# A change to a kernel

A Trainium2 kernel in raw Bass. Each change is traced through the code before it is run; then its result is given, and at the end why.

## The inputs

From the reference program:

~~~python
D_MODEL = 2048
BATCH = 1
SEQ = 256
DEPTH = 1
HEAD_DIM = 64
ATTN_HEADS = D_MODEL // 128
KV_HEADS = ATTN_HEADS // 4
Q_DIM = ATTN_HEADS * HEAD_DIM
KV_DIM = KV_HEADS * HEAD_DIM
WINDOW = 128
ATTN_BLOCK = 128
ROPE_THETA = 10000.0
D_INNER = D_MODEL
SSM_HEAD_DIM = 64
SSM_HEADS = D_INNER // SSM_HEAD_DIM
SSM_GROUPS = 4
D_STATE = 128
CONV_WIDTH = 4
CHUNK = 128
CONV_DIM = D_INNER + 2 * SSM_GROUPS * D_STATE
FFN_HIDDEN = -(-(8 * D_MODEL) // (3 * 256)) * 256
PLE_DIM = 256
IN_DIM = Q_DIM + 2 * KV_DIM + D_INNER + CONV_DIM + SSM_HEADS + 2 * D_MODEL
NORM_EPS = 1e-6
SSM_NORM_EPS = 1e-5
ATTN_WIDTH = D_MODEL // 2
N_Q_HEADS = ATTN_WIDTH // HEAD_DIM
N_KV_HEADS = N_Q_HEADS // 4
GQA_GROUP = N_Q_HEADS // N_KV_HEADS
N_BRANCH = 3
CMP_LEN = 32
CMP_STRIDE = 16
CMP_OVERLAP = CMP_LEN // CMP_STRIDE
SLC_LEN = 64
SLC_TOPK = 16
WINDOW_2 = 512
Q_BLOCK = 64
CONV_CHANNELS = D_MODEL - ATTN_WIDTH
CONV_TAPS = 31
D_MIX = ATTN_WIDTH + CONV_CHANNELS
FFN_CONV_TAPS = 3
def setup_inputs(seed=0):
    out = dict(first_inputs(seed))
    for name, value in second_inputs(seed + 1).items():
        if name != "x":
            out[name + "_2"] = value
    return out
def setup_inputs(seed=0):
    import zlib
    import numpy as np
    out = dict(_drawn_inputs(seed))
    spreads = {}
    factors = {'conv_b': 3.386,
     'd_skip': 3.203,
     'sinks': 7.612,
     'g_ple': 6.527,
     'mix_norm_g_2': 5.321,
     'cmp_pos_2': 2.846,
     'conv_b_2': 20.484,
     'conv_ln_g_2': 18.064,
     'conv_ln_b_2': 37.871,
     'ffn_norm_g_2': 3.89,
     'ffn_conv_b_2': 22.066,
     'final_norm_g_2': 22.075}
    for name, (base, spread) in spreads.items():
        noise = np.random.default_rng([zlib.crc32(name.encode()), seed]).standard_normal(out[name].shape)
        drawn = base * np.exp(spread * noise) if base else spread * noise
        out[name] = __import__('jax').numpy.asarray(drawn.astype(out[name].dtype))
    for name, factor in factors.items():
        out[name] = (out[name] * factor).astype(out[name].dtype)
    return out
~~~

## The kernel

This version passes the check below. Parts that the changes do not touch are left out, as marked.

~~~python
from collections import deque
import numpy as np
import concourse.bass as bass
from concourse import mybir
F32 = mybir.dt.float32
F32R = mybir.dt.float32r
I32 = mybir.dt.int32
ALU = mybir.AluOpType
ACT = mybir.ActivationFunctionType
AXX = mybir.AxisListType.X
P = 128
T = 256
D = 2048
KD = D // P
FFN = 5632
NEG = -1e30
NSUB = 4
NRAW = 6
NHL = 4
LEAD = 3
LAG = 1
MATS = ["ident", "rot", "dup0", "dup1", "rdup0", "rdup1", "triu", "negT", "ones", "anti"]
VECS = [("g_mix", 16), ("cw", 96), ("cb", 24), ("g_ssd", 16), ("dsk", 16), ("g_ffn", 16), ("g_ple", 16),
        ("g_fin", 16), ("gm2", 16), ("cw2", 248), ("cb2", 8), ("lng", 8), ("lnb", 8), ("gf2", 16),
        ("fcw", 264), ("fcb", 88), ("gfin2", 16), ("invf", 1)]
VOFF = {}
_o = 0
for _n, _w in VECS:
    VOFF[_n] = (_o, _w)
    _o += _w
NVEC = _o
class Queues:
    def __init__(self, sems):
        self.sems = sems
        self.q = {k: [] for k in ("pe", "act", "dve", "pool", "sp")}
        self.count = {k: 0 for k in sems}
        self.seen = {}
    def put(self, eng, fn, waits, inc=None, by=1):
        for w in waits:
            if w is None:
                continue
            name, value = w
            if self.seen.get((eng, name), 0) >= value:
                continue
            self.seen[(eng, name)] = value
            self.q[eng].append(("wait", self.sems[name], value))
        if inc is None:
            self.q[eng].append(("op", fn, None, 0))
            return None
        self.count[inc] += by
        self.q[eng].append(("op", fn, self.sems[inc], by))
        return (inc, self.count[inc])
    def run(self, eng, e):
        for item in self.q[eng]:
            if item[0] == "wait":
                e.wait_ge(item[1], item[2])
            else:
                _, fn, sem, by = item
                ins = fn(e)
                if sem is not None:
                    ins.then_inc(sem, by)
class Side:
    def __init__(self):
        self.todo, self.live, self.width = deque(), [], 1
    def extend(self, gens):
        self.todo.extend(gens)
    def step(self):
        while self.todo and len(self.live) < self.width:
            if isinstance(self.todo[0], int):
                if self.live:
                    break
                self.width = self.todo.popleft()
            else:
                self.live.append(self.todo.popleft())
        for g in list(self.live):
            if next(g, "end") == "end":
                self.live.remove(g)
    def drain(self):
        while self.todo or self.live:
            self.step()
class Acts:
    def __init__(self, tensor, base, n):
        self.t, self.base, self.n = tensor, base, n
        self.ready = [None] * n
        self.read = None
    def hi(self, k):
        return self.t[:, self.base + k, 0:T]
    def lo(self, k):
        return self.t[:, self.base + k, T:2 * T]
def hybrid_block_kernel(nc, a, out):
    names = ["pe", "act", "dve", "pool"]
    sems = {n: nc.alloc_semaphore(f"s_{n}") for n in names}
    for i in range(NRAW):
        sems[f"w{i}"] = nc.alloc_semaphore(f"s_w{i}")
    for n in ("cm", "mk", "p1", "p2", "cv", "row", "pos", "x0", "x1", "x2", "x3", "c33", "ohc", "rel", "bmw", "bmr", "p", "w1k", "w1v", "w2c", "out"):
        sems[n] = nc.alloc_semaphore(f"s_d_{n}")
    Q = Queues(sems)
    BASE = 16512
    top = [BASE]
    def place(name, shape, dt=F32, at=None):
        n = 4
        for s in shape[1:]:
            n *= s
        if at is None:
            at = top[0]
            top[0] += (n + 31) // 32 * 32
        return nc.alloc_sbuf_tensor_at(name, shape, dt, offset=at)
    RAW = [place(f"raw{i}", [P, NSUB, 256]) for i in range(NRAW)]
    WH = [place(f"wh{i}", [P, NSUB, 256], F32R) for i in range(NHL)]
    WL = [place(f"wl{i}", [P, NSUB, 256], F32R) for i in range(NHL)]
# ... lines 111 to 116 left out
    H = place("H", [P, 16, T])
    M9 = place("M9", [P, len(MATS), P])
    CV = place("CV", [P, NVEC])
    RB = [place("RB0", [P, T + 2]), place("RB1", [P, T + 2])]
    SQA = place("SQA", [P, 2, T])
    at_z = top[0]
    Z = [place("Z0", [P, 2, 286]), place("Z1", [P, 2, 286])]
    TA = place("TA", [P, 2, T])
    TB = place("TB", [P, 2, T])
    TC = place("TC", [P, 2, T])
    ROW = place("ROW", [P, 80])
    NAT = place("NAT", [P, 8, 2, 32])
    at_nat = top[0] - 2048
    W2 = nc.alloc_sbuf_tensor_at("W2C", [64, 2, 64], F32, offset=at_nat)
    GAT = nc.alloc_sbuf_tensor_at("GAT", [P, 2, 48], F32, offset=at_nat + 1024)
    CBI = place("CBI", [P, 30, 16])
    SM = place("SM", [P, 64])
    G12 = place("G12", [P, 16])
    assert top[0] <= 229368, top[0]
    XS = place("XS", [P, 16, T], at=at_ch)
    MG = place("MG", [P, 16, T], at=at_ch + 16384)
    QT = place("QT", [P, 8, T], at=at_ch + 16384)
    KDU = place("KDU", [P, 4, T], at=at_ch + 24576)
    VN = place("VN", [P, 2, T], at=at_ch + 28672)
    KT1 = place("KT1", [P, 2, T], at=at_ch + 30720)
    sc = at_big + 16384
    BCT = place("BCT", [P, 8, T], at=sc)
    COS = place("COS", [P, T], at=sc + 8192)
    SIN = place("SIN", [P, T], at=sc + 9216)
# ... lines 146 to 148 left out
    RO = place("RO", [P, 2, 2, T], at=sc + 18432)
    PI = place("PI", [P, T], I32, at=sc + 22528)
    XD = place("XD", [P, 2, 512], at=sc + 8192)
    XDS = place("XDS", [P, 512], at=sc + 12288)
    STG = place("STG", [P, 512], at=sc + 14336)
    BNC = place("BNC", [P, 3, P], at=sc + 16384)
    DEC = [place(f"DEC{i}", [P, 4, P], at=sc + 17920 + 2048 * i) for i in range(2)]
    CXE = [place(f"CXE{i}", [P, 4, P], at=sc + 22016 + 2048 * i) for i in range(2)]
    ECS = place("ECS", [P, 4, P], at=sc + 26112)
    C33 = place("C33", [33, 400], at=at_big)
    OHC = place("OHC", [33, 3840], at=sc + 12288)
    RV = place("RV", [16, 384], at=at_big + 2048)
    BM = place("BM", [P, 16, T], at=at_ch)
# ... lines 162 to 165 left out
    VC = place("VC", [15, T], at=bg + 4096)
    KDC = place("KDC", [P, 4, 15], at=bg + 5120)
    SX2 = [place("SX2a", [P, 2, 384], at=bg + 5376), place("SX2b", [P, 2, 384], at=at_z)]
    PT2 = [place("PT2a", [P, 2, 384], at=bg + 8448), place("PT2b", [P, 2, 384], at=at_z + 4576)]
    SCM = [place("SCMa", [P, 2, 2, 15], at=bg + 11520), place("SCMb", [P, 2, 2, 15], at=at_z + 3072)]
    BLK = place("BLK", [P, 32, 30], at=bg + 5376)
    KTC = place("KTC", [P, 2, T], at=bg + 9216)
    PSC = place("PSC", [P, 2, 32], at=bg + 11264)
    GCM = place("GCM", [64, 60], at=bg + 11776)
    GTM = place("GTM", [64, 60], at=bg + 12032)
    W1 = [place("W1K", [P, 32, 64], at=at_ah), place("W1V", [P, 32, 64], at=at_ah + 8192)]
    BMR = place("BMR", [P, 16, T], at=at_ah + 16384)
    CC = [place(f"CC{i}", [P, T], at=at_ah + (8 + i) * 2048 + 1024) for i in range(8)]
    PPT = place("PPT", [P, 2, T], at=at_ch)
    PHL = place("PHL", [P, 2, 512], F32R, at=at_ch + 2048)
    PR = place("PR", [P, 16, T], at=at_ch + 8192)
    PS = nc.alloc_psum_tensor("PS", [P, 8, 512], F32)
    scratch = nc.dram_tensor("bias_rows", [16, 384], F32).ap()
    def mat(n):
        return M9[:, MATS.index(n), :]
    def vec(n, i=0, w=1):
        o = VOFF[n][0] + i
        return CV[:, o:o + w]
    def pe(fn, *w, inc=False):
        return Q.put("pe", fn, w, "pe" if inc else None)
    def act(fn, *w):
        return Q.put("act", fn, (*w, ("act", Q.count["act"] + 1 - LAG)), "act")
    def dve(fn, *w):
        return Q.put("dve", fn, (*w, ("dve", Q.count["dve"] + 1 - LAG)), "dve")
    def pool(fn, *w):
        return Q.put("pool", fn, w, "pool")
    def load(eng, name, dst, src, *w):
        return Q.put(eng, lambda e: e.dma_start(dst, src), w, name, 16)
    def mm(o, l, r, start=True, stop=True):
        return lambda e: e.matmul(o, l, r, start=start, stop=stop, skip_group_check=True)
    def tr(o, i, ident):
        return lambda e: e.transpose(o, i, ident)
    def tt(o, x, y, op):
        return lambda e: e.tensor_tensor(o, x, y, op)
    def ts(o, x, s1, s2, o0, o1=None):
        if o1 is None:
            return lambda e: e.tensor_scalar(o, x, s1, None, o0)
        return lambda e: e.tensor_scalar(o, x, s1, s2, o0, o1)
    def stt(o, x, s, y, o0, o1):
        return lambda e: e.scalar_tensor_tensor(out=o, in0=x, scalar=s, in1=y, op0=o0, op1=o1)
    def af(o, x, f, **k):
        return lambda e: e.activation(o, x, f, **k)
    def cp(o, x):
        return lambda e: e.tensor_copy(o, x)
    ADD, SUB, MUL, MAX, MIN = ALU.add, ALU.subtract, ALU.mult, ALU.max, ALU.min
    def two(ap):
        return ap.unsqueeze(1).broadcast_to([ap.shape[0], 2, ap.shape[1]])
    def last(ap, n):
        return ap.unsqueeze(ap.ndim).broadcast_to(list(ap.shape) + [n])
    def bank(b):
        return PS[:, b, :].rearrange("p (m t) -> p m t", m=2)
    free = {b: None for b in range(8)}
    rd = {}
    def f32(ap):
        return ap.bitcast(F32)
    def split_to(dst, k, v, tok, scale=1.0, *w):
        hi = act(af(dst.hi(k), v, ACT.Copy, scale=scale), tok, *w)
        lo = dve(stt(dst.lo(k), v, scale, f32(dst.hi(k)), MUL, SUB), hi, tok, *w)
        dst.ready[k] = lo
        return lo
    units = []
    def unit(w, row0, nk, c0, rhs, evac, nc_=256, natural=False, gens=(), before=None, mid=None,
             banks=(0, 1, 2), pace=1):
        units.append(dict(w=w, row0=row0, nk=nk, c0=c0, rhs=rhs, evac=evac, nc=nc_, nat=natural,
                          gens=list(gens), before=before, mid=mid, banks=banks, pace=pace))
    def run_stream(start):
# ... lines 237 to 246 left out
        def fetch(s):
            u, k, n = subs[s]
            r0 = u["row0"] + k * P
            src = u["w"][r0:r0 + n * P, u["c0"]:u["c0"] + u["nc"]].rearrange("(t p) n -> p t n", p=P)
            tok = load("sp", f"w{s % NRAW}", RAW[s % NRAW][:, 0:n, 0:u["nc"]], src, rawfree.get(s - NRAW))
            hilo[s] = tok
        def split(s):
            u, k, n = subs[s]
            tok = hilo[s]
            raw = RAW[s % NRAW][:, 0:n, 0:u["nc"]]
            hi = WH[s % NHL][:, 0:n, 0:u["nc"]]
            lo = WL[s % NHL][:, 0:n, 0:u["nc"]]
            h = act(af(hi, raw, ACT.Copy), tok, pesub.get(s - NHL))
            d = dve(tt(lo, raw, f32(hi), SUB), tok, h)
            rawfree[s] = d
            hilo[s] = d
# ... lines 263 to 274 left out
        for s, (u, k, n) in enumerate(subs):
# ... lines 276 to 320 left out
            if k + n == u["nk"]:
                rhs.read = tok
                if u["mid"]:
                    u["mid"]()
# ... lines 325 to 330 left out
    def drain(_=None):
        side.drain()
    class Norm:
        def __init__(self, i, n, eps):
            self.i, self.n, self.eps = i, n, eps
            self.tok = None
            self.first = True
        def add(self, src, tok, *w):
            s = act(af(TB[:, :, :], src, ACT.Square), tok, rd.get("TB"), *w)
            if self.first:
                t = dve(cp(SQA[:, :, :], TB[:, :, :]), s, rd.get("SQA"))
                self.first = False
            else:
                t = dve(tt(SQA[:, :, :], SQA[:, :, :], TB[:, :, :], ADD), s, self.last)
            rd["TB"] = t
            self.last = t
        def finish(self, b=7):
# ... lines 348 to 355 left out
            r = RB[self.i]
            v = dve(ts(r[:, :], o[:, 0:T + 2], 1.0 / self.n, self.eps, MUL, ADD), t)
            free[b] = v
            v = act(af(r[:, :], r[:, :], ACT.Sqrt), v)
            self.tok = dve(lambda e: e.reciprocal(r[:, :], r[:, :]), v)
            return self.tok
        def rb(self):
            return RB[self.i][:, 0:T]
        def rn(self, c):
            return RB[self.i][:, T + c:T + c + 1]
# ... lines 366 to 377 left out
    def clear_pads(*w):
        for i in range(2):
            pads[i] = pool(lambda e, i=i: e.memset(Z[i][:, :, 0:30], 0.0), *w)
    clear_pads()
    sinks, dtb, alog = ROW[:, 0:16], ROW[:, 16:48], ROW[:, 48:80]
    NSK = SM[:, 0:16]
# ... lines 384 to 386 left out
    def start():
        for i in range(4):
            for k in range(4 * i, 4 * i + 4):
                w0 = act(af(U1.hi(k), H[:, k, :], ACT.Copy, scale=vec("g_mix", k)), cvt, xts[i])
                U1.ready[k] = dve(stt(U1.lo(k), H[:, k, :], vec("g_mix", k), f32(U1.hi(k)), MUL, SUB), w0, cvt,
                                  xts[i])
            yield
# ... lines 394 to 396 left out
        v = dve(cp(ang, PI[:, :]), post)
        v = dve(ts(ang, ang, vec("invf"), None, MUL), v, cvt)
        BIGM = 12582912.0
        v = dve(ts(kk, ang, float(np.float32(1 / (2 * np.pi))), BIGM, MUL, ADD), v)
        v = dve(ts(kk, kk, -BIGM, None, ADD), v)
        c1, c2 = 6.25, 0.033203125
        c3 = float(np.float32(np.round((2 * np.pi - c1 - c2) * 2 ** 27) / 2 ** 27))
        c4 = float(np.float32(2 * np.pi - c1 - c2 - c3))
        src = ang
        for c in (c1, c2, c3, c4):
            v = dve(stt(r0, kk, -c, src, MUL, ADD), v)
            src = r0
        lim = 3.1415925
        v = dve(ts(r0, r0, lim, -lim, MIN, MAX), v)
        s1 = act(af(SIN[:, :], r0, ACT.Sin), v)
        v = dve(ts(kk, r0, -1.0, None, MUL), v)
        v = dve(tt(kk, kk, r0, MAX), v)
        v = dve(ts(kk, kk, -1.0, float(np.float32(np.pi / 2)), MUL, ADD), v)
        st1["trig"] = act(af(COS[:, :], kk, ACT.Sin), v, s1)
        st1["oh"] = load("pool", "ohc", OHC[:, :], a["ohc"], st1["trig"])
        st1["nsk"] = dve(ts(NSK, sinks, -1.0, None, MUL), rowt)
        st1["aex"] = act(af(alog, alog, ACT.Exp), rowt)
        st1["g12"] = dve(tt(G12[:, :], vec("g_fin", 0, 16), vec("gm2", 0, 16), MUL), cvt)
    def biases():
        bt = pe(mm(PS[0:16, 6, 0:384], C33[:, 384:400], C33[:, 0:384]), c33t, free[6], inc=True)
        for i in range(30):
            ct = pe(mm(PS[:, 5, i * 16:(i + 1) * 16], OHC[:, i * P:(i + 1) * P], C33[:, 384:400]), st1["oh"], free[5],
                    inc=i == 29)
        rd["OHC"] = ct
        yield
        rv = dve(cp(RV[:, :], PS[0:16, 6, 0:384]), bt)
        free[6] = rv
        st1["bmw"] = load("pool", "bmw", scratch, RV[:, :], rv)
        st1["cbi"] = free[5] = dve(cp(CBI[:, :, :].rearrange("p a b -> p (a b)"), PS[:, 5, 0:480]), ct)
        yield
    w_in = a["w_in"]
    def ev_q(i):
        def f(b, tok):
            o = QT[:, 2 * i:2 * i + 2, :]
            v = dve(stt(o, bank(b), 0.125, two(N1.rb()), MUL, MUL), tok, N1.tok)
            st1["q"][i] = v
            return v
        return f
    def rope_q(i):
        o = QT[:, 2 * i:2 * i + 2, :]
        b = 6
        pe(mm(PS[:, b, 0:T], mat("rot"), QT[:, 2 * i, :]), st1["q"][i], free[b], cmt)
        tok = pe(mm(PS[:, b, T:512], mat("rot"), QT[:, 2 * i + 1, :]), inc=True)
        yield
        x = RO[:, 0, :, :]
        v = dve(tt(x, bank(b), two(SIN[:, :]), MUL), tok, st1["trig"], rd["OHC"])
        free[b] = v
        y = dve(tt(o, o, two(COS[:, :]), MUL))
        st1["q"][i] = dve(tt(o, o, x, ADD), y)
        yield
    def ev_k(b, tok):
        v = dve(tt(KT1[:, :, :], bank(b), two(N1.rb()), MUL), tok, N1.tok)
        st1["k"] = v
        return v
    def rope_k(t):
        for b, n in ((5, "dup"), (6, "rdup")):
            for hp in range(2):
                tok = pe(mm(PS[:, b, hp * T:(hp + 1) * T], mat(f"{n}{hp}"), KT1[:, t, :]), st1["k"], free[b], inc=True)
        yield
        x, y = RO[:, 0, :, :], RO[:, 1, :, :]
        v1 = dve(tt(x, bank(5), two(COS[:, :]), MUL), tok, st1["trig"])
        v2 = dve(tt(y, bank(6), two(SIN[:, :]), MUL), tok)
        free[5], free[6] = v1, v2
        v = dve(tt(KDU[:, 2 * t:2 * t + 2, :], x, y, ADD), v2)
        st1["kd"][2 * t] = st1["kd"][2 * t + 1] = v
        yield
    def ev_v(b, tok):
        for c in range(2):
            v = act(af(VN[:, c, :], PS[:, b, c * T:(c + 1) * T], ACT.Copy, scale=N1.rn(c)), tok, N1.tok)
        st1["v"] = v
        return v
    AT = Acts(BIGt, 0, 8)
    def attn1(t):
# ... lines 475 to 484 left out
        NM, DEN, ES, RC = (SM[:, 16 + 16 * u + 4 * i:20 + 16 * u + 4 * i].rearrange("p (h b) -> p h b", b=2) for i in range(4))
# ... lines 486 to 504 left out
                tok = pe(tr(PS[:, S0 + hh, c * 128:(c + 1) * 128], SX[:, hh, c * 128:(c + 1) * 128], mat("ident")),
                         s, free[S0 + hh], inc=True)
        rd[kx] = tok
        s = act(af(PT[:, :, :], PS[:, S0:S0 + 2, 0:384], ACT.Copy), tok, rd.get(kp))
        free[S0] = free[S0 + 1] = s
        yield
        for hh in range(2):
            o = PS[hh * 64:hh * 64 + 64, 5, :]
            vv = [VN[:, c, j * 64:(j + 1) * 64] for c in range(2)]
            pe(mm(o[:, 0:128], vv[0], PT[:, hh, 0:128]), s, free[5], st1["v"])
            pe(mm(o[:, 128:256], vv[0], PT[:, hh, 128:256], True, False))
            tok = pe(mm(o[:, 128:256], vv[1], PT[:, hh, 256:384], False, True), inc=True)
        rd[kp] = tok
        free[5] = split_to(AT, t, PS[:, 5, 0:T], tok, 1.0, st1["bmw"])
        st1["attn"] = tok
        yield
    def n_(i):
        return NAT[:, i, :, :]
    DT, AN, NCS, DSE = n_(0), n_(1), n_(2), n_(3)[:, 0, :]
    def ev_dt(b, tok):
        x, ax, e_, s_, q_, w_ = DT, n_(4), n_(5), n_(6), n_(7), AN
        for c in range(2):
            v = dve(stt(x[:, c, :], PS[:, b, c * 32:(c + 1) * 32], N1.rn(c), dtb, MUL, ADD), tok, N1.tok, rowt)
        fr = v
        v = dve(ts(ax, x, -1.0, None, MUL), v)
        v = dve(tt(ax, ax, x, MAX), v)
        s = act(af(e_, ax, ACT.Exp, scale=-1.0), v)
        v = dve(ts(s_, e_, 2.0, None, ADD), s)
        v = dve(lambda e: e.reciprocal(s_, s_), v)
        v = dve(tt(s_, s_, e_, MUL), v)
        v = dve(tt(q_, s_, s_, MUL), v)
        v = dve(ts(w_, q_, 1.0 / 17, 1.0 / 15, MUL, ADD), v)
        for c in (13, 11, 9, 7, 5, 3, 1):
            v = dve(tt(w_, w_, q_, MUL), v)
            v = dve(ts(w_, w_, 1.0 / c, None, ADD), v)
        v = dve(tt(w_, w_, s_, MUL), v)
        v = dve(ts(x, x, 0.0, None, MAX), v)
        v = dve(stt(x, w_, 2.0, x, MUL, ADD), v)
        v = dve(stt(AN, x, -1.0, alog.unsqueeze(1).broadcast_to([P, 2, 32]), MUL, MUL), v, st1["aex"])
        st1["dt"] = v
        return fr
    def cums():
        o = PS[:, 7, :]
        for c in range(2):
            pe(mm(o[:, c * 32:(c + 1) * 32], mat("triu"), AN[:, c, :]), st1["dt"], free[7])
        tok = pe(mm(o[:, 64:96], mat("ones"), AN[:, 0, :]), inc=True)
        yield
        v = dve(ts(NCS, o[:, 0:64].rearrange("p (c h) -> p c h", c=2), -1.0, None, MUL), tok)
        v = dve(tt(DSE, o[:, 64:96], NCS[:, 0, :], ADD), v)
        free[7] = v
        st1["cs"] = act(af(DSE, DSE, ACT.Exp), v)
        yield
    xbc_ready = [None] * 12
    def ev_xbc(i):
        def f(b, tok):
            z = Z[i % 2]
            fr = v = dve(tt(z[:, :, 30:286], bank(b), two(N1.rb()), MUL), tok, N1.tok, pads[i % 2], rd.get(f"Z{i % 2}"))
            for k in range(4):
                w = v
                for m in range(2):
                    c = 2 * i + m
                    x = z[:, m, 27 + k:27 + k + T]
                    if k == 0:
                        v = dve(ts(TA[:, m, :], x, vec("cw", 4 * c), vec("cb", c), MUL, ADD), w, rd.get("TA"))
                    else:
                        v = dve(stt(TA[:, m, :], x, vec("cw", 4 * c + k), TA[:, m, :], MUL, ADD), w)
            s = act(af(TB[:, :, :], TA[:, :, :], ACT.Tanh, scale=0.5), v, rd.get("TB"))
            v = dve(stt(TC[:, :, :], TB[:, :, :], 1.0, TA[:, :, :], ADD, MUL), s, rd.get("TC"))
            rd["TB"] = v
            dst = XS[:, 2 * i:2 * i + 2, :] if i < 8 else BCT[:, 2 * (i - 8):2 * (i - 8) + 2, :]
            xbc_ready[i] = rd["TC"] = act(af(dst, TC[:, :, :], ACT.Copy, scale=0.5), v)
            return fr
        return f
    y_ready = [None] * 8
    def ssd(g):
        rdy = [xbc_ready[2 * g], xbc_ready[2 * g + 1], xbc_ready[8 + g // 2], xbc_ready[10 + g // 2], st1["cs"]]
        Bt, Ct = BCT[:, g, :], BCT[:, 4 + g, :]
        for c in range(2):
            for i in range(4):
                tok = pe(tr(PS[:, 3 + c, i * P:(i + 1) * P], XS[:, 4 * g + i, c * P:(c + 1) * P], mat("ident")),
                         *rdy, free[3], free[4], inc=True)
        pe(tr(PS[:, 5, 0:P], Bt[:, 0:P], mat("ident")), free[5])
        for c in range(2):
            tk2 = pe(mm(PS[:, 5, (1 + c) * P:(2 + c) * P], Bt[:, c * P:(c + 1) * P], Ct[:, c * P:(c + 1) * P]),
                     inc=True)
        s0 = act(af(BNC[:, :, :].rearrange("p a b -> p (a b)"), PS[:, 5, 0:384], ACT.Copy), tk2, st1["attn"],
                 rd.get("BNC"))
        free[5] = s0
        for c in range(2):
            v = dve(tt(XD[:, c, :].rearrange("p (h d) -> p h d", d=64),
                       PS[:, 3 + c, :].rearrange("p (h d) -> p h d", d=64),
                       last(DT[:, c, 8 * g:8 * g + 8], 64), MUL), tok, st1["attn"], rd.get("XD"))
        free[3] = free[4] = v
        xd = v
        xds = dve(tt(XDS[:, :].rearrange("p (h d) -> p h d", d=64), XD[:, 0, :].rearrange("p (h d) -> p h d", d=64),
                     last(DSE[:, 8 * g:8 * g + 8], 64), MUL), v)
        yield
        tok = pe(mm(PS[:, 5, :], BNC[:, 0, :], XDS[:, :]), xds, s0, inc=True)
        stt_ = act(af(STG[:, :], PS[:, 5, :], ACT.Copy), tok, rd.get("STG"))
        free[5] = stt_
        def decays(n):
            c, hf = n // 2, n % 2
            h0 = 8 * g + 4 * hf
            bb = 3 + hf
            dk = DEC[n % 2]
            for i in range(4):
                tok = pe(mm(PS[:, bb, i * P:(i + 1) * P], AN[:, c, h0 + i:h0 + i + 1].broadcast_to([P, P]),
                            mat("triu")), free[bb], inc=True)
            bv = PS[:, bb, :].rearrange("p (i l) -> p i l", l=P)
            v = dve(tt(dk[:, :, :], bv, mat("negT").unsqueeze(1).broadcast_to([P, 4, P]), ADD), tok,
                    rd.get(f"DEC{n % 2}"))
            free[bb] = v
            for i in range(4):
                s = act(af(dk[:, i, :], dk[:, i, :], ACT.Exp, bias=NCS[:, c, h0 + i:h0 + i + 1]), v)
            if c == 1:
                e = act(af(ECS[:, :, :], bv, ACT.Exp), v, rd.get("ECS"))
                free[bb] = e
            mt = dve(tt(dk[:, :, :], dk[:, :, :], BNC[:, 1 + c, :].unsqueeze(1).broadcast_to([P, 4, P]), MUL), s, s0)
            if c == 1:
                mt = rd["ECS"] = dve(tt(CXE[hf][:, :, :], ECS[:, :, :],
                                        Ct[:, P:2 * P].unsqueeze(1).broadcast_to([P, 4, P]), MUL), e,
                                     rd.get(f"CXE{hf}"))
            return mt
        mt = decays(0)
        yield
        for n in range(4):
# ... lines 631 to 642 left out
            for i in range(2):
                tile = 4 * g + 2 * hf + i
                y = XS[:, tile, c * P:(c + 1) * P]
                v = dve(stt(y, y, vec("dsk", tile), PS[:, 6, i * P:(i + 1) * P], MUL, ADD), tok)
            free[6] = v
            if c == 1:
# ... lines 649 to 660 left out
    def ev_ga(i):
        def f(b, tok):
            v = dve(tt(TA[:, :, :], bank(b), two(N1.rb()), MUL), tok, rd.get("TA"))
            rd["TA"] = s = act(af(MG[:, 2 * i:2 * i + 2, :], TA[:, :, :], ACT.Tanh, scale=0.5), v)
            mg[i] = s
            return v
        return f
    def ev_oa(i):
        def f(b, tok):
            o = MG[:, 2 * i:2 * i + 2, :]
            mg[i] = dve(stt(o, o, 1.0, bank(b), ADD, MUL), tok, mg[i])
            return mg[i]
        return f
# ... lines 674 to 677 left out
    YH = Acts(BIGt, 0, 16)
    N2 = Norm(1, D, 1e-5)
    def ev_z(i):
        def f(b, tok):
            z = Z[i % 2][:, :, 30:286]
            fr = v = dve(tt(z, bank(b), two(N1.rb()), MUL), tok)
            s = act(af(TA[:, :, :], z, ACT.Tanh, scale=0.5), v, rd.get("TA"))
            v = dve(stt(TA[:, :, :], TA[:, :, :], 1.0, z, ADD, MUL), s)
            v = dve(stt(TC[:, :, :], TA[:, :, :], 0.5, XS[:, 2 * i:2 * i + 2, :], MUL, MUL), v, rd.get("TC"),
                    y_ready[i])
            N2.add(TC[:, :, :], v)
            for m in range(2):
                k = 2 * i + m
                rd["TC"] = act(af(YH.hi(k), TC[:, m, :], ACT.Copy, scale=vec("g_ssd", k)), v, AT.read, st1["ssd"])
                YH.ready[k] = dve(stt(YH.lo(k), TC[:, m, :], vec("g_ssd", k), f32(YH.hi(k)), MUL, SUB), rd["TC"],
                                  AT.read, st1["ssd"])
            return fr
        return f
    def before_z():
        drain()
        st1["ssd"] = rd["XD"]
    for i in range(8):
        unit(w_in, 0, 16, 1536 + 256 * i, U1, ev_z(i), before=before_z if i == 0 else None)
    GSB = XS
    gs = [None] * 8
    def ev_gs(i):
        def f(b, tok):
            v = dve(tt(TA[:, :, :], bank(b), two(N1.rb()), MUL), tok, rd.get("TA"))
            rd["TA"] = gs[i] = act(af(GSB[:, 2 * i:2 * i + 2, :], TA[:, :, :], ACT.Tanh, scale=0.5), v)
            return v
        return f
    for i in range(8):
        unit(w_in, 0, 16, 8736 + 256 * i, U1, ev_gs(i), mid=N2.finish if i == 0 else None)
    MH = Acts(AHt, 0, 16)
    def ev_os(i):
        def f(b, tok):
            s_ = slice(2 * i, 2 * i + 2)
            fr = v = dve(tt(TA[:, :, :], bank(b), two(N2.rb()), MUL), tok, N2.tok, rd.get("TA"))
            v = dve(stt(TA[:, :, :], GSB[:, s_, :], 1.0, TA[:, :, :], ADD, MUL), v, gs[i])
            v = dve(tt(TA[:, :, :], TA[:, :, :], MG[:, s_, :], ADD), v)
            for m in range(2):
                split_to(MH, 2 * i + m, TA[:, m, :], v, 0.5, U1.read)
            rd["TA"] = MH.ready[2 * i + 1]
            return fr
        return f
    for i in range(8):
        unit(a["w_ssd_br"], 0, 16, 256 * i, YH, ev_os(i))
    def ev_h(i, nxt=None, norms=(), prev=lambda: None):
        def f(b, tok):
            h = H[:, 2 * i:2 * i + 2, :]
            fr = v = dve(tt(h, h, bank(b), ADD), tok, rd.get("H"))
            if nxt is not None:
                finish_h(i, v, nxt, norms, prev())
            return fr
        return f
    def finish_h(i, v, nxt, norms, pw):
        h = H[:, 2 * i:2 * i + 2, :]
        dst, gv = nxt
        for m in range(2):
            k = 2 * i + m
            s = act(af(dst.hi(k), H[:, k, :], ACT.Copy, scale=gv(k)), v, pw)
            dst.ready[k] = dve(stt(dst.lo(k), H[:, k, :], gv(k), f32(dst.hi(k)), MUL, SUB), s, pw)
        for n in norms:
            n.add(h, v)
    F1 = Acts(CHt, 0, 16)
    N3 = Norm(0, D, 1e-6)
    for i in range(8):
        unit(a["w_o"], 0, 16, 256 * i, MH, ev_h(i, (F1, lambda k: vec("g_ffn", k)), [N3], lambda: mhw()))
    def mhw():
        return MH.ready[15]
    WIDE = (0, 1, 2, 3, 4)
    def ffn(wg, gcol, wu, ucol, wd, fin, norm, evg, evu, last_h, free0, between=None):
        fr = free0
        for half in range(2):
            A = Acts(BIGt, 0, 22)
# ... lines 753 to 756 left out
            for i in range(8):
                if between and half and i == 3:
                    between()
                unit(wd, 2816 * half, 22, 256 * i, A, last_h(i) if half else ev_h(i), banks=WIDE)
            fr = lambda A=A: A.read
        return A
    def evg1(half, i, A):
        def f(b, tok):
            z = Z[i % 2][:, :, 30:286]
            fr = v = dve(tt(z, bank(b), two(N3.rb()), MUL), tok, N3.tok)
            s = act(af(TA[:, :, :], z, ACT.Tanh, scale=0.5), v, rd.get("TA"))
            rd["g"] = dve(stt(TA[:, :, :], TA[:, :, :], 1.0, z, ADD, MUL), s)
            return fr
        return f
    def evu1(half, i, A, fr_):
        def f(b, tok):
            fr = v = dve(tt(TC[:, :, :], bank(b), two(N3.rb()), MUL), tok, rd.get("TC"), N3.tok)
            v = dve(tt(TC[:, :, :], TC[:, :, :], TA[:, :, :], MUL), v, rd["g"])
            for m in range(2):
                split_to(A, 2 * i + m, TC[:, m, :], v, 0.5, fr_())
            rd["TC"] = A.ready[2 * i + 1]
            return fr
        return f
    P1H = Acts(AHt, 0, 16)
    N4 = Norm(1, D, 1e-6)
    PH = Acts(PHL, 0, 2)
    pr = [None] * 8
    def load_p():
        pt = load("pool", "p", PPT[:, :, :], a["pT"].rearrange("(t p) n -> p t n", p=P), F1.read)
        for k in range(2):
            split_to(PH, k, PPT[:, k, :], pt, 1.0, F1.read)
    def ev_pp(i):
        def f(b, tok):
            pr[i] = act(af(PR[:, 2 * i:2 * i + 2, :], bank(b), ACT.Copy), tok, F1.read)
            return pr[i]
        return f
    def p_units():
        units[-2]["mid"] = load_p
        for i in range(8):
            unit(a["w_ple_proj"], 0, 2, 256 * i, PH, ev_pp(i), banks=WIDE)
    A1 = ffn(a["w_gate"], 0, a["w_up"], 0, a["w_down"], F1, N3, evg1, evu1,
             lambda i: ev_h(i, (P1H, lambda k: vec("g_ple", k)), [N4], lambda: MH.read), lambda: YH.read, p_units)
    U2 = Acts(BIGt, 0, 16)
    N5, N6 = Norm(0, D, 1e-6), Norm(1, D, 1e-6)
    sqb = [None]
    def ev_pg(i):
        def f(b, tok):
            h = H[:, 2 * i:2 * i + 2, :]
            fr = v = dve(tt(TA[:, :, :], bank(b), two(N4.rb()), MUL), tok, N4.tok, rd.get("TA"))
            s = act(af(TA[:, :, :], TA[:, :, :], ACT.Tanh, scale=0.5), v)
            v = dve(stt(TC[:, :, :], TA[:, :, :], 1.0, PR[:, 2 * i:2 * i + 2, :], ADD, MUL), s, pr[i], rd.get("TC"))
            rd["TA"] = v
            v = dve(stt(h, TC[:, :, :], 0.5, h, MUL, ADD), v, rd.get("H"))
            finish_h(i, v, (U2, lambda k: G12[:, k:k + 1]), [], A1.read)
            N5.add(h, v)
            for m in range(2):
                s = act(af(TB[:, m, :], H[:, 2 * i + m, :], ACT.Square, scale=vec("g_fin", 2 * i + m)), v, rd["TB"])
            if i == 0:
                rd["TB"] = sqb[0] = dve(cp(SQB, TB[:, :, :]), s)
            else:
                rd["TB"] = sqb[0] = dve(tt(SQB, SQB, TB[:, :, :], ADD), s, sqb[0])
            return fr
        return f
    SQB = Z[1][:, :, 30:286]
    for i in range(8):
        unit(a["w_ple_gate"], 0, 16, 256 * i, P1H, ev_pg(i), mid=N4.finish if i == 0 else None, banks=WIDE)
    st2 = {"q": [None] * 4, "kd": {}, "v": {}}
    RX = RB[0]
    RU = RB[1]
    def join():
# ... lines 827 to 836 left out
        v = dve(tt(ta, RX[:, :], RX[:, :], MUL), t5, rd.get("TA"))
        v = dve(stt(ta, o[:, 0:T + 2], 1.0 / D, ta, MUL, MUL), v, t)
        free[6] = v
        v = dve(ts(ta, ta, 1e-6, None, ADD), v)
        s = act(af(ta, ta, ACT.Sqrt), v)
        v = dve(lambda e: e.reciprocal(ta, ta), s)
        N6.tok = dve(tt(RU[:, :], ta, RX[:, :], MUL), v)
        for k in range(16):
            v = dve(stt(H[:, k, :], H[:, k, :], vec("g_fin", k), RX[:, 0:T], MUL, MUL), t5, U2.ready[15])
        st2["x"] = v
        rd["TA"] = v
        st2["bmr"] = load("pool", "bmr", BMR[:, :, :], bass.AP(scratch.tensor, 0, [[1, P], [384, 16], [1, T]]), st1["bmw"],
                          P1H.read)
        w1 = a["cmp_w1"]
        for kv in range(2):
            src = w1[kv].rearrange("(l d) e -> d l e", d=64)
            for hp in range(2):
                st2[f"w1{kv}"] = load("pool", "w1k" if kv == 0 else "w1v", W1[kv][hp * 64:hp * 64 + 64, :, :], src,
                                      P1H.read)
        st2["w2"] = load("pool", "w2c", W2[:, 0:2, :], a["cmp_w2"].rearrange("k d e -> d k e"), P1H.read)
        yield
    def turn_bias():
        for i in range(4):
            for b in range(2):
                h = 4 * i + 2 * b
                tok = pe(mm(PS[:, 3 + b, :], mat("anti"), BMR[:, h:h + 2, :]), st2["bmr"], free[3 + b], inc=True)
            rd["CC"] = tok
            yield
            for b in range(2):
# ... lines 866 to 872 left out
        def f(b, tok):
            v = dve(tt(KTC[:, :, :], bank(b), two(N6.rb()), MUL), tok, N6.tok, rd.get("KTC"))
            blk = BLK[:, :, :].rearrange("p l (t n) -> p l t n", t=2)
            pos = a_pos[kv]
            for t in range(2):
                base = KTC[:, t, :]
                fr2 = dve(tt(blk[:, :, t, :],
                             bass.AP(KTC, t * T, [[2 * T, P], [1, 32], [16, 15]]),
                             last(pos, 15), ADD), v, rd.get("BLK"), *st2["pos"])
            rd["BLK_w"] = fr2
            return v
        return f
    a_pos = [None, None]
    def compress(kv):
# ... lines 887 to 896 left out
        s = act(af(GCM[:, :], GTM[:, :], ACT.Tanh, scale=0.5), v, rd.get("GCM"))
        v = dve(stt(GCM[:, :], GCM[:, :], 1.0, GTM[:, :], ADD, MUL), s)
        v = dve(ts(GCM[:, :], GCM[:, :], 0.5, None, MUL), v)
        yield
        if kv == 0:
# ... lines 902 to 918 left out
    def ev_k2(br):
        def f(b, tok):
            z = Z[br][:, :, 30:286]
            rd["k2"] = dve(tt(z, bank(b), two(N6.rb()), MUL), tok, N6.tok, rd.get("SQB"))
            return rd["k2"]
        return f
    def dup_k2(br):
        z = Z[br][:, :, 30:286]
        for t in range(2):
            b = 5 + t
            for hp in range(2):
                tok = pe(mm(PS[:, b, hp * T:(hp + 1) * T], mat(f"dup{hp}"), z[:, t, :]), rd["k2"], free[b], inc=True)
        rd["SX21"] = tok
        yield
        for t in range(2):
            b = 5 + t
            v = dve(cp(KD2[:, br, 2 * t:2 * t + 2, :], bank(b)), tok, st2["x"])
            free[b] = v
        st2["kd"][br] = v
        yield
    def ev_v2(br):
        def f(b, tok):
            for c in range(2):
                v = act(af(VN2[:, br, c, :], PS[:, b, c * T:(c + 1) * T], ACT.Copy, scale=RU[:, T + c:T + c + 1]),
                        tok, N6.tok, A1.read)
            st2["v"][br] = v
            return v
        return f
    def ev_q2(i):
        def f(b, tok):
            st2["q"][i] = dve(stt(Q2[:, 2 * i:2 * i + 2, :], bank(b), 0.125, two(N6.rb()), MUL, MUL), tok, N6.tok,
                              st2["x"])
            return st2["q"][i]
        return f
    def ev_gate(b, tok):
        for c in range(2):
            v = dve(ts(GAT[:, c, :], PS[:, b, c * 48:(c + 1) * 48], RU[:, T + c:T + c + 1], None, MUL), tok, N6.tok)
        s = act(af(GAT[:, :, :], GAT[:, :, :], ACT.Tanh, scale=0.5), v)
        st2["gate"] = dve(ts(GAT[:, :, :], GAT[:, :, :], 0.5, 0.5, MUL, ADD), s)
        return v
    MX = Acts(AHt, 0, 16)
    def ev_ca(i):
        def f(b, tok):
            rd["ca"] = dve(tt(TC[:, :, :], bank(b), two(N6.rb()), MUL), tok, N6.tok, rd.get("TC"))
            return rd["ca"]
        return f
    cvin = [None] * 4
    SCC = SQA
    def ev_cg(i):
        def f(b, tok):
            z = Z[i % 2]
            fr = v = dve(tt(TA[:, :, :], bank(b), two(N6.rb()), MUL), tok, rd.get("TA"))
            s = act(af(TA[:, :, :], TA[:, :, :], ACT.Tanh, scale=0.5), v)
            v = dve(stt(TC[:, :, :], TA[:, :, :], 1.0, TC[:, :, :], ADD, MUL), s, rd["ca"])
            v = dve(ts(z[:, :, 30:286], TC[:, :, :], 0.5, None, MUL), v, rd.get(f"Z{i % 2}"),
                    rd.get("SQB") if i else None, pads[i % 2])
            rd["TC"] = v
            cvin[i] = v
            return fr
        return f
    def conv31(i):
        z = Z[i % 2]
        v = cvin[i]
        for k in range(31):
            w = v
            for m in range(2):
                c = 2 * i + m
                x = z[:, m, k:k + T]
                o = CC[c][:, :]
                if k == 0:
                    v = dve(ts(o, x, vec("cw2", 31 * c), vec("cb2", c), MUL, ADD), w, P1H.read, rd["CC"])
                else:
                    v = dve(stt(o, x, vec("cw2", 31 * c + k), o, MUL, ADD), w)
            if k % 8 == 7:
                yield
        for m in range(2):
            c = 2 * i + m
            if c == 0:
                v = dve(cp(SCC[:, 0, :], CC[c][:, :]), v, rd.get("SQA"))
            else:
                v = dve(tt(SCC[:, 0, :], SCC[:, 0, :], CC[c][:, :], ADD), v)
        rd["scc"] = v
        yield
    def layer_norm():
        tok = pe(mm(PS[:, 7, 0:T], mat("ones"), SCC[:, 0, :]), rd["scc"], free[7], inc=True)
        yield
        mean = TA[:, 0, :]
        v = dve(ts(mean, PS[:, 7, 0:T], 1.0 / 1024, None, MUL), tok, rd.get("TA"))
        free[7] = v
        for c in range(8):
            x = CC[c][:, :]
            v1 = dve(tt(x, x, mean, SUB), v)
            s = act(af(TB[:, c % 2, :], x, ACT.Square), v1, rd.get("TB"), rd.get(f"TB{c % 2}"))
            if c == 0:
                v2 = dve(cp(SCC[:, 0, :], TB[:, 0, :]), s, tok)
            else:
                v2 = dve(tt(SCC[:, 0, :], SCC[:, 0, :], TB[:, c % 2, :], ADD), s, v2)
            rd[f"TB{c % 2}"] = v2
        tok = pe(mm(PS[:, 7, 0:T], mat("ones"), SCC[:, 0, :]), v2, free[7], inc=True)
        yield
        rs = TA[:, 1, :]
        v = dve(ts(rs, PS[:, 7, 0:T], 1.0 / 1024, 1e-6, MUL, ADD), tok)
        free[7] = v
        s = act(af(rs, rs, ACT.Sqrt), v)
        v0 = dve(lambda e: e.reciprocal(rs, rs), s)
        for c in range(8):
            x = CC[c][:, :]
            z = TC[:, c % 2, :]
            v = dve(tt(x, x, rs, MUL), v0)
            v = dve(ts(x, x, vec("lng", c), vec("lnb", c), MUL, ADD), v)
            s = act(af(TB[:, c % 2, :], x, ACT.Tanh, scale=0.5), v, rd[f"TB{c % 2}"])
            v = dve(stt(z, TB[:, c % 2, :], 1.0, x, ADD, MUL), s, rd.get("TC"), rd.get(f"TC{c % 2}"))
            rd[f"TB{c % 2}"] = v
            rd[f"TC{c % 2}"] = split_to(MX, 8 + c, z, v, 0.5)
        rd["TA"] = rd["TC"] = rd["TB"] = rd["PT21"] = rd["TC1"]
        rd["SQA"] = tok
        yield
    def attn2(t):
        j = t // 2
        u = t % 2
        S0, OB, SX, PT, SC = (3, 6)[u], (5, 2)[u], SX2[u], PT2[u], SCM[u]
        kx, kp, kc = f"SX2{u}", f"PT2{u}", f"SCM{u}"
        NM, DEN, RC = (SM[:, 16 + 16 * u + 4 * i:20 + 16 * u + 4 * i].rearrange("p (h b) -> p h b", b=2) for i in range(3))
        first = [True, True]
        for br in range(2):
            for hh in range(2):
                q, k = Q2[hh * 64:hh * 64 + 64, t, :], KD2[hh * 64:hh * 64 + 64, br, j, :]
                pe(mm(PS[:, S0 + hh, 0:128], q[:, 0:128], k[:, 0:128]), st2["q"][t // 2], st2["kd"][br], free[S0],
                   free[S0 + 1])
                tok = pe(mm(PS[:, S0 + hh, 128:384], q[:, 128:256], k[:, 0:256]), inc=True)
# ... lines 1049 to 1075 left out
            for hh in range(2):
                vv = [VN2[:, br, c, j * 64:(j + 1) * 64] for c in range(2)]
                pe_wait = (s, st2["v"][br], free[OB])
                pe(mm(PS[hh * 64:hh * 64 + 64, OB, 0:P], vv[0], PT[:, hh, 0:128], first[hh], False), *pe_wait)
                first[hh] = False
                pe(mm(PS[hh * 64:hh * 64 + 64, OB, P:2 * P], vv[0], PT[:, hh, 128:256], False, False))
                tok = pe(mm(PS[hh * 64:hh * 64 + 64, OB, P:2 * P], vv[1], PT[:, hh, 256:384], False, False), inc=True)
            rd[kp] = tok
        for hh in range(2):
            for b in range(2):
                tok = pe(mm(PS[:, S0 + hh, b * 15:(b + 1) * 15], Q2[hh * 64:hh * 64 + 64, t, b * P:(b + 1) * P],
                            KDC[hh * 64:hh * 64 + 64, j, :]), st2["kdc"], free[S0], free[S0 + 1], inc=True)
        cb = CBI[:, :, :].rearrange("p (b n) h -> p b n h", b=2)
        for hh in range(2):
            v = dve(tt(SC[:, hh, :, :], PS[:, S0 + hh, 0:30].rearrange("p (b n) -> p b n", b=2),
                       cb[:, :, :, 2 * t + hh], ADD), tok, rd.get(kc))
        free[S0] = free[S0 + 1] = v
        v = dve(lambda e: e.tensor_reduce(NM, SC[:, :, :, :], AXX, MAX), v)
# ... lines 1094 to 1098 left out
        v = dve(lambda e: e.reciprocal(RC, DEN), v)
        v1 = dve(ts(NM, NM, -1e29, None, ALU.is_gt), v1)
        v = dve(tt(RC, RC, NM, MUL), v, v1)
        for hh in range(2):
# ... lines 1103 to 1111 left out
        rd[kc] = tok
# ... lines 1113 to 1119 left out
        rd[kp] = tok
        free[OB] = split_to(MX, t, PS[:, OB, 0:T], tok, 1.0, st2["w1read"])
        yield
    def load_pos():
        post_ = load("pool", "p1", PSC[0:64, :, :], a["cmp_posT"], A1.read)
        post2 = load("pool", "p2", PSC[64:128, :, :], a["cmp_posT"], A1.read)
        st2["pos"] = (post_, post2)
        a_pos[0], a_pos[1] = PSC[:, 0, :], PSC[:, 1, :]
    def pre_cmp():
        load_pos()
        for _ in join():
            pass
    for i in range(4):
        unit(w_in2, 0, 16, 2608 + 256 * i, U2, ev_ca(i), mid=pre_cmp if i == 0 else None,
             gens=[turn_bias()] if i == 0 else ())
        unit(w_in2, 0, 16, 3632 + 256 * i, U2, ev_cg(i), before=drain if i == 0 else None, gens=[conv31(i)])
    for br in range(2):
        unit(w_in2, 0, 16, 1536 + 512 * br, U2, ev_k2(br), before=drain,
             gens=([layer_norm()] if br == 0 else []) + [dup_k2(br)])
        unit(w_in2, 0, 16, 1792 + 512 * br, U2, ev_v2(br), natural=True)
    unit(w_in2, 0, 16, 1024, U2, ev_cmp(0), before=drain, gens=[compress(0)])
    unit(w_in2, 0, 16, 1280, U2, ev_cmp(1), before=drain, gens=[compress(1)])
    unit(w_in2, 0, 16, 2560, U2, ev_gate, nc_=48, natural=True)
    for i in range(4):
        unit(w_in2, 0, 16, 256 * i, U2, ev_q2(i), before=drain if i == 1 else None, banks=(0, 1),
             gens=([2] if i == 0 else []) + [attn2(2 * i), attn2(2 * i + 1)] + ([1] if i == 3 else []))
    class View:
        def __init__(self, src, k0):
            self.s, self.k0 = src, k0
            self.read = None
        @property
        def ready(self):
            return self.s.ready[self.k0:]
        def hi(self, k):
            return self.s.hi(self.k0 + k)
        def lo(self, k):
            return self.s.lo(self.k0 + k)
    def ev_add(i):
        h = H[:, 2 * i:2 * i + 2, :]
        return lambda b, tok: dve(tt(h, h, bank(b), ADD), tok, st2["x"])
    MXC, MXA = View(MX, 8), View(MX, 0)
    for i in range(8):
        unit(a["w_out_2"], 1024, 8, 256 * i, MXC, ev_add(i), banks=(0, 1))
    F2 = Acts(CHt, 0, 16)
    N7 = Norm(0, D, 1e-6)
    for i in range(8):
        unit(a["w_out_2"], 0, 8, 256 * i, MXA, ev_h(i, (F2, lambda k: vec("gf2", k)), [N7], lambda: attn_done()),
             before=drain if i == 0 else None,
             mid=(lambda: clear_pads(MX.ready[7], rd["SX21"], rd["PT21"], rd["SCM1"])) if i == 0 else None)
    def attn_done():
        return MX.ready[7]
    def conv3(z, o, col, v, *w):
        first = [act(af(o[:, m, :], z[:, m, 28:28 + T], ACT.Identity, scale=vec("fcw", 3 * (col + m)),
                        bias=vec("fcb", col + m)), v, *w) for m in range(2)]
        for k in (1, 2):
            for m in range(2):
                x = z[:, m, 28 + k:28 + k + T]
                v = dve(stt(o[:, m, :], x, vec("fcw", 3 * (col + m) + k), o[:, m, :], MUL, ADD), first[m])
        return v
    def evg2(half, i, A):
        def f(b, tok):
            fr = v = dve(tt(Z[0][:, :, 30:286], bank(b), two(N7.rb()), MUL), tok, N7.tok, rd.get("Z0"), pads[0])
            v = conv3(Z[0], TA, 44 + 2 * (11 * half + i), v, rd.get("TA"))
            s = act(af(TB[:, :, :], TA[:, :, :], ACT.Tanh, scale=0.5), v, rd.get("TB"))
            rd["g"] = rd["TB"] = dve(stt(TA[:, :, :], TB[:, :, :], 1.0, TA[:, :, :], ADD, MUL), s)
            return fr
        return f
    def evu2(half, i, A, fr_):
        def f(b, tok):
            fr = v = dve(tt(Z[1][:, :, 30:286], bank(b), two(N7.rb()), MUL), tok, N7.tok, rd.get("Z1"), pads[1])
            v = conv3(Z[1], TC, 2 * (11 * half + i), v, rd.get("TC"))
            v = dve(tt(TC[:, :, :], TC[:, :, :], TA[:, :, :], MUL), v, rd["g"])
            for m in range(2):
                split_to(A, 2 * i + m, TC[:, m, :], v, 0.5, fr_())
            rd["TC"] = A.ready[2 * i + 1]
            return fr
        return f
    N8 = Norm(1, D, 1e-6)
    def ev_fin(i):
        def f(b, tok):
            h = H[:, 2 * i:2 * i + 2, :]
            v = dve(tt(h, h, bank(b), ADD), tok)
            N8.add(h, v)
            return v
        return f
    ffn(a["w_up_2"], FFN, a["w_up_2"], 0, a["w_down_2"], F2, N7, evg2, evu2, ev_fin, lambda: MXA.read)
    run_stream(start())
    N8.finish()
    outv = out.rearrange("(t p) n -> p t n", p=P)
    for i in range(8):
        for k in (2 * i, 2 * i + 1):
            v = dve(stt(H[:, k, :], H[:, k, :], vec("gfin2", k), N8.rb(), MUL, MUL), N8.tok)
        load("sp", "out", outv[:, 2 * i:2 * i + 2, :], H[:, 2 * i:2 * i + 2, :], v)
    Q.q["sp"].append(("wait", sems["out"], Q.count["out"]))
    with nc.Block() as block:
        @block.sync
        def _(e):
            Q.run("sp", e)
        @block.gpsimd
        def _(e):
            Q.run("pool", e)
        @block.scalar
        def _(e):
            Q.run("act", e)
        @block.vector
        def _(e):
            Q.run("dve", e)
        @block.tensor
        def _(e):
            Q.run("pe", e)
def _cols(v):
    v = np.asarray(v)
    return v.reshape(-1, P).T
def _taps(w):
    w = np.asarray(w)
    k, c = w.shape
    return w.reshape(k, c // P, P).transpose(2, 1, 0).reshape(P, -1)
def _bucket(dist):
    n = np.maximum(dist, 0)
    nf = np.maximum(n, 1).astype(np.float32)
    large = 16 + (np.log(nf / np.float32(16)) / np.float32(np.log(8.0)) * np.float32(16)).astype(np.int32)
    return np.where(n < 16, n, np.minimum(large, 31))
# ... lines 1242 to 1283 left out
def kernel(**inputs):
# ... lines 1285 to 1289 left out
    parts = dict(
        g_mix=_cols(x["g_mix"][0]), cw=_taps(x["conv_w"][0]), cb=_cols(x["conv_b"][0]), g_ssd=_cols(x["g_ssd"][0]),
        dsk=dsk, g_ffn=_cols(x["g_ffn"][0]), g_ple=_cols(x["g_ple"][0]), g_fin=_cols(x["g_final"]),
        gm2=_cols(x["mix_norm_g_2"][0]), cw2=_taps(x["conv_w_2"][0]), cb2=_cols(x["conv_b_2"][0]),
        lng=_cols(x["conv_ln_g_2"][0]), lnb=_cols(x["conv_ln_b_2"][0]), gf2=_cols(x["ffn_norm_g_2"][0]),
        fcw=_taps(x["ffn_conv_w_2"][0]), fcb=_cols(x["ffn_conv_b_2"][0]), gfin2=_cols(x["final_norm_g_2"]),
        invf=invf)
    arrays = {
# ... lines 1298 to 1315 left out
    for name, v in arrays.items():
        v = np.ascontiguousarray(v)
        feed[f"in_{name}"] = v
        args[name] = nc.dram_tensor(f"in_{name}", v.shape, mybir.dt.from_np(v.dtype), kind="ExternalInput").ap()
    out = nc.dram_tensor("out_T", (D, T), F32, kind="ExternalOutput").ap()
# ... lines 1321 to 1324 left out
~~~

## The check

Each version is built for the chip and then run in the instruction-level simulator with its race detector on. The run must end, and the outputs must be finite and agree with the reference within bounds. A version can fail by a data race, a semaphore race, a deadlock, NaN or inf, wrong values, a read of memory that it has not written, or a refusal by the build. The simulator fills memory that was never written with NaN and refuses most reads of bytes that still belong to an earlier tile.

## Change 1, to the kernel above

~~~diff
--- before.py
+++ after.py
@@ -18,7 +18,7 @@
 NRAW = 6
 NHL = 4
 LEAD = 3
-LAG = 1
+LAG = 2
 MATS = ["ident", "rot", "dup0", "dup1", "rdup0", "rdup1", "triu", "negT", "ones", "anti"]
 VECS = [("g_mix", 16), ("cw", 96), ("cb", 24), ("g_ssd", 16), ("dsk", 16), ("g_ffn", 16), ("g_ple", 16),
         ("g_fin", 16), ("gm2", 16), ("cw2", 248), ("cb2", 8), ("lng", 8), ("lnb", 8), ("gf2", 16),
@@ -559,15 +559,16 @@
         def f(b, tok):
             z = Z[i % 2]
             fr = v = dve(tt(z[:, :, 30:286], bank(b), two(N1.rb()), MUL), tok, N1.tok, pads[i % 2], rd.get(f"Z{i % 2}"))
+            w = [v, v]
             for k in range(4):
-                w = v
                 for m in range(2):
                     c = 2 * i + m
                     x = z[:, m, 27 + k:27 + k + T]
                     if k == 0:
-                        v = dve(ts(TA[:, m, :], x, vec("cw", 4 * c), vec("cb", c), MUL, ADD), w, rd.get("TA"))
+                        v = dve(ts(TA[:, m, :], x, vec("cw", 4 * c), vec("cb", c), MUL, ADD), w[m], rd.get("TA"))
                     else:
-                        v = dve(stt(TA[:, m, :], x, vec("cw", 4 * c + k), TA[:, m, :], MUL, ADD), w)
+                        v = dve(stt(TA[:, m, :], x, vec("cw", 4 * c + k), TA[:, m, :], MUL, ADD), w[m])
+                    w[m] = v
             s = act(af(TB[:, :, :], TA[:, :, :], ACT.Tanh, scale=0.5), v, rd.get("TB"))
             v = dve(stt(TC[:, :, :], TB[:, :, :], 1.0, TA[:, :, :], ADD, MUL), s, rd.get("TC"))
             rd["TB"] = v
@@ -978,17 +979,17 @@
         return f
     def conv31(i):
         z = Z[i % 2]
-        v = cvin[i]
+        w = [cvin[i]] * 2
         for k in range(31):
-            w = v
             for m in range(2):
                 c = 2 * i + m
                 x = z[:, m, k:k + T]
                 o = CC[c][:, :]
                 if k == 0:
-                    v = dve(ts(o, x, vec("cw2", 31 * c), vec("cb2", c), MUL, ADD), w, P1H.read, rd["CC"])
+                    v = dve(ts(o, x, vec("cw2", 31 * c), vec("cb2", c), MUL, ADD), w[m], P1H.read, rd["CC"])
                 else:
-                    v = dve(stt(o, x, vec("cw2", 31 * c + k), o, MUL, ADD), w)
+                    v = dve(stt(o, x, vec("cw2", 31 * c + k), o, MUL, ADD), w[m])
+                w[m] = v
             if k % 8 == 7:
                 yield
         for m in range(2):
@@ -1174,7 +1175,7 @@
         for k in (1, 2):
             for m in range(2):
                 x = z[:, m, 28 + k:28 + k + T]
-                v = dve(stt(o[:, m, :], x, vec("fcw", 3 * (col + m) + k), o[:, m, :], MUL, ADD), first[m])
+                v = first[m] = dve(stt(o[:, m, :], x, vec("fcw", 3 * (col + m) + k), o[:, m, :], MUL, ADD), first[m])
         return v
     def evg2(half, i, A):
         def f(b, tok):
~~~

### Trace

1. The hunks, in order.
 - `LAG = 2`: changes the value in the self-wait that `act` and `dve` add, `Q.count[...] + 1 - LAG`. It touches semaphores `s_act` and `s_dve` and every ACT and DVE instruction.
 - `ev_xbc`: the four-tap chain keeps one token per half, `w = [v, v]`. Buffers Z0/Z1 and TA.
 - `conv31`: the same for 31 taps. Buffers Z0/Z1 and CC[2i], CC[2i+1].
 - `conv3`: `v = first[m] = dve(...)`, so tap 2 waits for tap 1. Buffers TA or TC.

2. The self-wait by numbers. If `Q.count["dve"]` is 100, the next instruction is number 101. Formerly it waited for 100, so everything earlier had finished. Now it waits for 99, so only number 100 may still be running. The Trainium skill's VectorE page warns that the pipeline drain does not make a same-engine read after write safe, and that a semaphore or one intervening instruction removes the hazard. Here every instruction that reads its immediate predecessor's result must therefore name that token, or the token of an instruction that itself waited for it. For the first instruction the value is -1 and `put` skips it, since `seen` defaults to 0.

3. Can a token now cover too little? `dve` returns the count after its own increment. Count n needs all n increments, and each instruction adds one. A wait for the last of two half-tile writes therefore covers both, as in `tanh` after `ev_xbc`. `put` skips only values that the queue has already waited for, and waits stay in queue order. The tokens keep their meaning.

4. `ev_xbc`, i = 0. Let the z write be number 50. k=0: m=0 is 51 and waits for 50; m=1 is 52 and names `w[1]` = 50. k=1: 53 reads TA half 0 and waits for 51; 54 waits for 52. k=3: 57 waits for 55, 58 for 56. TA half 0 and half 1 are disjoint, so the pair in flight does not overlap. `v` ends at 58, and the ACT Tanh waits for 58, which covers 57. The TC instruction waits for `s`, closing TA and TB. Closed by `w[m] = v`.

5. `conv31`, i = 0. `w = [cvin[i]] * 2` is a two-element list of tokens that are replaced singly, so no aliasing arises. k=0 waits for cvin, `P1H.read` and `rd["CC"]`; k=15 m=0 waits for k=14 m=0; k=30 likewise. The yields after k=7, 15 and 23 leave `w` intact in the generator. After the loop `v` is the k=30, m=1 token. `cp(SCC[:, 0, :], CC[c])` waits for it, which covers half 0, and the add for m=1 names that `v`. For i = 3 the first add reads an SCC written more than sixty DVE instructions earlier. Closed.

6. `conv3`. `first` begins as two ACT tokens. k=1 m=0 waits for ACT m=0, k=1 m=1 for ACT m=1; both slots become DVE tokens; k=2 waits for its own k=1. `return v` gives the k=2, m=1 token. In `evg2` the Tanh waits for it; in `evu2` the TC multiply waits for it and for `rd["g"]`. Closed.

7. Do unchanged DVE chains lean on the old full wait? `ev_dt`: every line from `ts(ax, x...)` to AN carries `v` or `s`, and the two c writes are covered by the second token. Trig: each `kk`/`r0` line carries `v`. `cums`: DSE names the NCS token. `ev_os`, `evu1`, `ev_pg` and `ev_cg` pass `v` through each in-place step. `layer_norm`: `v1`, `s`, `v2`, `v0` are named, and the SCC accumulation names the former `v2`. `Norm.add` names `self.last`. None of these needs the dropped wait.

8. `rope_q` has a bare instruction: `y = dve(tt(o, o, two(COS[:, :]), MUL))`. Does it read its predecessor? The predecessor writes RO, while this one reads QT. QT's writer `ev_q` is earlier than that predecessor, so count-1 covers it, and COS is covered by the `trig` wait before it in the queue. PE's read of QT is covered by `tok` there too. The add names `y`, whose count includes the RO write. Closed.

9. ACT to ACT. `decays` runs four Exp on four different slices after `v`, and DVE waits for the last. `split_to` writes `hi`, then DVE waits for it. `start` gives COS both `v` and `s1`. In `ev_pg` the two Square writes to TB wait for `rd["TB"]`. The stream's `split` has its DVE wait for `h`. Each ACT result reaches its reader by token.

10. Reuse of a buffer just read by the same engine. `ev_z` leaves `rd["TC"]` at the ACT copy although the last `lo` also reads TC on DVE. The next `ev_z` issues z, TA and then TC, so that `lo` is at least three back and the self-wait covers it. `evg1` overwrites TA on ACT after a later DVE token, which covers the old TA reader. `evg2` does the same through its z write.

11. `rope_k` or `rope_q` back to back: the next RO write waits for PE, whose own waits reach the RO producers rather than the add that reads RO. If no DVE instruction lands between, that add may be the one still in flight. Both are same-queue VectorE instructions in order, the read belonging to the earlier. The skill's gap says the next instruction ordinarily starts after the pipe empties, and the stale cases it measures are reads after writes, but it also says that unheld instructions may start earlier. The unit schedule deciding adjacency is partly left out, so this stays a possible, not shown, write-after-read race.

12. Partly left out, among others: `attn1`, `attn2`, `compress`, `finish`, `join`, `run_stream`, `ssd`, `turn_bias`. The visible parts name tokens: in `attn2`, NM's reduction waits for the last SC add, and RC waits for `v` and `v1`; in `join`, each `ta` step after the first carries `v` or `s`. An unseen adjacent read could still lack one.

13. Legality and deadlock. No operand, shape or placement changes. The self-wait value falls, and the new tokens belong to earlier instructions of the same queue, so no cycle can be added.

14. Forecast: the riskiest accesses are the in-place tap accumulations, above all `conv3`'s second tap, and `first[m] = dve(...)` closes that. `rope_q`'s bare multiply closes by distance two. What remains is a possible RO overwrite and unseen lines, neither shown to fail. A pass is expected, with a data race as the alternative.

Verdict before the run: it passes the check (chance of passing: 73 in 100).

### Result

The version passed the check.

## Why change 1 passed

A near version failed with a data race:

~~~text
RaceCondition: Single-core race (core 0)
READ(TA_74) without proper synchronization with prior op WRITE(TA_74) which is DVE instruction #2063, but this READ is only synchronized with DVE instructions through #2062.
Prior Instruction I-13651 : DVE TensorScalarPtr wait:S[s_act]>=1382 out=[dt.float32@TA_74_set:[[512, 128], [1, 256]]] in=[dt.float32@Z0_72_set+29:[[572, 128], [1, 256]], dt.float32@CV_68_set+653:[[889, 128], [1, 1]], dt.float32@TA_74_set:[[512, 128], [1, 256]]] op0=AluOpType.mult reverse0=False op1=AluOpType.add reverse1=False apply_transpose=False is_tensor_scalar_addr=False is_scalar_tensor_tensor=True is_tensor_tensor_scan=False negate_second_output=False  update:S[s_dve]++1
[cut]
~~~

From that version to this one (the hunks that bear on the fault; 3 others are left out):

~~~diff
--- before.py
+++ after.py
@@ -19,5 +19,5 @@
 NHL = 4
 LEAD = 3
-LAG = 3
+LAG = 2
 MATS = ["ident", "rot", "dup0", "dup1", "rdup0", "rdup1", "triu", "negT", "ones", "anti"]
 VECS = [("g_mix", 16), ("cw", 96), ("cb", 24), ("g_ssd", 16), ("dsk", 16), ("g_ffn", 16), ("g_ple", 16),
@@ -1175,5 +1176,5 @@
             for m in range(2):
                 x = z[:, m, 28 + k:28 + k + T]
-                v = dve(stt(o[:, m, :], x, vec("fcw", 3 * (col + m) + k), o[:, m, :], MUL, ADD), first[m])
+                v = first[m] = dve(stt(o[:, m, :], x, vec("fcw", 3 * (col + m) + k), o[:, m, :], MUL, ADD), first[m])
         return v
     def evg2(half, i, A):
~~~

The rule is in the code and the message: a DVE read of earlier DVE output must be reached by a wait or an explicit drain, and with LAG = 2 every DVE and every ACT instruction waits for all earlier ones of its own queue but its immediate predecessor.

The nearest danger is `conv3` in `evg2`. The message's prior write reads `Z0_72_set+29` and `CV_68_set+653`. `fcw` starts at column 520, and 653 - 520 = 133 = 3*44 + 1, so it is tap k=1, m=0, first unit of half 0: #2063. Then k=1, m=1 is 2064, and k=2, m=0, likely the flagged read, is 2065. At LAG = 3, 2065 waits only for 2064 + 1 - 3 = 2062, as the message says; the old `first[m]` was still an ACT token.

Here `LAG = 2` gives 2063, and `v = first[m] = dve(...)` names 2063 as well. Either line covers this pair; neither was run alone. In the starting kernel LAG = 1 made 2065 wait for 2064.

Links to an immediate predecessor, which LAG no longer covers, carry tokens in the printed chains.

The VectorE page says one intervening DVE op removed the measured stale reads, and 2064 intervenes, yet the checker requires a wait. What the near version does on a chip is not run.

The trace in hindsight. Step 6 decided it: it follows tap 2 to tap 1's token, the pair in the near version's message; step 2 supplies the count-1 rule. Step 14 credits `first[m] = dve(...)`; the trace does not add that the self-wait of step 2 alone also reaches tap 1 two instructions back. The per-half tokens of steps 4 and 5 are, from k=1 on, covered at that same distance. Step 11's RO overwrite was left possible: this run reports no race there, but does not show what a chip does. LAG = 1 covered that overwrite in the starting kernel. Step 12 rested on left-out lines; the run reports no race in them.

To carry over. When a blanket same-engine wait is loosened to leave the last N instructions uncovered, check each in-place chain whose producer lies within N instructions for an explicit token, counting interleaved halves as distance.
